# A change to a kernel

A Trainium2 kernel in Tile. Each change is traced through the code before it is run; then its result is given, and at the end why.

## The inputs

From the reference program:

~~~python
D_MODEL = 2048
BATCH = 1
SEQ = 256
DEPTH = 1
N_MEM = 256
HG_HEADS = 16
HG_KDIM = 128
HG_VDIM = 128
D_HG = HG_HEADS * HG_KDIM
D_HG_V = HG_HEADS * HG_VDIM
M2_HEADS = 32
M2_HEADDIM = 64
D_M2 = M2_HEADS * M2_HEADDIM
M2_GROUPS = 8
M2_DSTATE = 128
M2_CONV = 4
D_XBC = D_M2 + 2 * M2_GROUPS * M2_DSTATE
CHUNK = 64
XA_HEADS = 4
XA_HEADDIM = D_MODEL // XA_HEADS
D_FF = 5632
FFN_CONV = 3
NORM_EPS = 1e-6
M2_NORM_EPS = 1e-5
LB_FLOOR = 1e-30
IN_SPLITS = (D_HG, D_HG, D_HG_V, D_HG_V, D_M2, D_XBC, M2_HEADS, D_MODEL, D_MODEL)
N_IN = D_HG + D_HG + D_HG_V + D_HG_V + D_M2 + D_XBC + M2_HEADS + D_MODEL + D_MODEL
kernel_name = "hybrid_hgrn2_mamba2_gated_xattn_convglu"
_drawn_inputs = setup_inputs
def setup_inputs(seed: int = 0) -> dict:
    key = jax.random.key(seed)
    ks = jax.random.split(key, 32)
    L = DEPTH
    f32 = jnp.float32
    def nrm(k, shape, scale):
        return jax.random.normal(k, shape, f32) * scale
    dt0 = jnp.exp(jax.random.uniform(ks[8], (L, M2_HEADS), f32) * (math.log(0.1) - math.log(0.001))
                  + math.log(0.001))
    return {
        "x": nrm(ks[0], (BATCH, SEQ, D_MODEL), 1.0),
        "mem": nrm(ks[1], (BATCH, N_MEM, D_MODEL), 1.0),
        "mix_norm_g": 1.0 + nrm(ks[2], (L, D_MODEL), 0.02),
        "w_in": nrm(ks[3], (L, D_MODEL, N_IN), D_MODEL ** -0.5),
        "hg_lb_logits": 1.0 + nrm(ks[4], (L, D_HG), 0.3),
        "hg_norm_g": 1.0 + nrm(ks[5], (L, D_HG_V), 0.02),
        "m2_conv_w": nrm(ks[6], (L, M2_CONV, D_XBC), M2_CONV ** -0.5),
        "m2_conv_b": nrm(ks[7], (L, D_XBC), 0.02),
        "m2_dt_bias": dt0 + jnp.log(-jnp.expm1(-dt0)),
        "m2_A_log": jnp.log(jax.random.uniform(ks[9], (L, M2_HEADS), f32, 1.0, 16.0)),
        "m2_D": 1.0 + nrm(ks[10], (L, M2_HEADS), 0.1),
        "m2_norm_g": 1.0 + nrm(ks[11], (L, D_M2), 0.02),
        "w_branch_hg": nrm(ks[12], (L, D_HG_V, D_MODEL), D_HG_V ** -0.5),
        "w_branch_m2": nrm(ks[13], (L, D_M2, D_MODEL), D_M2 ** -0.5),
        "w_out": nrm(ks[14], (L, D_MODEL, D_MODEL), D_MODEL ** -0.5),
        "mem_norm_g": 1.0 + nrm(ks[15], (D_MODEL,), 0.02),
        "xa_norm_g": 1.0 + nrm(ks[16], (L, D_MODEL), 0.02),
        "xa_wq": nrm(ks[17], (L, D_MODEL, D_MODEL), D_MODEL ** -0.5),
        "xa_wkv": nrm(ks[18], (L, D_MODEL, 2 * D_MODEL), D_MODEL ** -0.5),
        "xa_wo": nrm(ks[19], (L, D_MODEL, D_MODEL), D_MODEL ** -0.5),
        "ffn_norm_g": 1.0 + nrm(ks[20], (L, D_MODEL), 0.02),
        "ffn_w_up": nrm(ks[21], (L, D_MODEL, 2 * D_FF), D_MODEL ** -0.5),
        "ffn_conv_w": nrm(ks[22], (L, FFN_CONV, D_FF), FFN_CONV ** -0.5),
        "ffn_conv_b": nrm(ks[23], (L, D_FF), 0.02),
        "ffn_w_down": nrm(ks[24], (L, D_FF, D_MODEL), D_FF ** -0.5),
        "final_norm_g": 1.0 + nrm(ks[25], (D_MODEL,), 0.02),
    }
def setup_inputs(seed=0):
    import zlib
    import numpy as np
    out = dict(_drawn_inputs(seed))
    spreads = {}
    factors = {'hg_norm_g': 5.746,
     'm2_conv_b': 4.096,
     'm2_norm_g': 6.069,
     'mem_norm_g': 8.0,
     'xa_norm_g': 8.0,
     'ffn_norm_g': 4.325,
     'ffn_conv_b': 6.233,
     'final_norm_g': 2.725}
    for name, (base, spread) in spreads.items():
        noise = np.random.default_rng([zlib.crc32(name.encode()), seed]).standard_normal(out[name].shape)
        drawn = base * np.exp(spread * noise) if base else spread * noise
        out[name] = __import__('jax').numpy.asarray(drawn.astype(out[name].dtype))
    for name, factor in factors.items():
        out[name] = (out[name] * factor).astype(out[name].dtype)
    return out
~~~

## The kernel

This version passes the check below. Parts that the changes do not touch are left out, as marked.

~~~python
from contextlib import ExitStack
import numpy as np
import concourse.bass as bass
import concourse.tile as tile
from concourse import mybir
from concourse._compat import with_exitstack
F32 = mybir.dt.float32
F32R = mybir.dt.float32r
I32 = mybir.dt.int32
U8 = mybir.dt.uint8
AF = mybir.ActivationFunctionType
ALU = mybir.AluOpType
# ... lines 13 to 15 left out
P = 128
T = 256
D = 2048
# ... lines 19 to 26 left out
LEVELS = (1, 2, 4, 8, 16, 32, 64)
PCOLS = {}
# ... lines 29 to 37 left out
NS = 6
# ... lines 39 to 46 left out
def down_steps(half):
# ... lines 48 to 51 left out
    for s, ordinary in enumerate((2, 1, 1, 1, 1, 1, 1, 1, 1) if half else (4, 2, 2, 2, 2, 1, 1)):
        steps += [(False, rest.pop(0)) for _ in range(ordinary)] + [(True, s)]
# ... lines 54 to 57 left out
def hybrid_trunk(ctx, tc, xT, memT, par, cst, msk, w_k0, w_ka, w_va, w_h0, w_hg, w_hv, w_hog, w_ghg, w_bhg, w_dt,
                 w_z, w_m2, w_gm2, w_gm2g, w_bm2g, w_bm2, w_out, w_q, w_o, w_up, w_ut, w_dn, fin_g, x_rows, outT):
    nc = tc.nc
    V, S, G, PE = nc.vector, nc.scalar, nc.gpsimd, nc.tensor
    cp = ctx.enter_context(tc.tile_pool(name="cp", bufs=1))
    dp = ctx.enter_context(tc.tile_pool(name="dp", bufs=1, space=DRAM))
    big = ctx.enter_context(tc.tile_pool(name="big", bufs=1))
    wp = ctx.enter_context(tc.tile_pool(name="wp", bufs=3))
    pj = ctx.enter_context(tc.tile_pool(name="pj", bufs=4, space=PSUM))
    pl = ctx.enter_context(tc.tile_pool(name="pl", bufs=2, space=PSUM))
    pm_ = ctx.enter_context(tc.tile_pool(name="pmisc", bufs=2, space=PSUM))
# ... lines 69 to 73 left out
    order = [w_ka[n] for n in range(KD - NS)]
    sums = set()
    def grouped(w, at=3):
        sums.update(len(order) + i for i, (seven, _) in enumerate(group_steps(at)) if seven)
        return [w[i] for i in range(KD // 2)]
    order += grouped(w_h0, 4)
    for h in range(1, HEADS, 2):
        order += [w_hg[h - 1 + i // 2, i % 2] for i in range(4)]
        q = h // 4 + 1
        tok = w_ghg[h % 4 // 2] if q == HEADS // 4 else w_hog[q - 1] if h % 4 == 1 else w_hv[q - 1]
        order += [tok[i] for i in range(4)]
    order += [w_dt[0]] + [w_z[0, i] for i in range(4)] + [w_m2[0, i] for i in range(4)]
    for c in range(4):
        order += [w_ghg[c, i] for i in range(4) if c >= 2] + [w_bhg[c, i] for i in range(4)]
    for g in range(1, GROUPS):
        order += [w_z[g // 2, i] for i in range(4) if g % 2 == 0] + [w_m2[g, i] for i in range(4)]
    order += [w_gm2[c, i] for c in range(2) for i in range(4)]
    order += grouped(w_gm2g)
    order += grouped(w_bm2g)
    order += [w_bm2[c, i] for c in range(2) for i in range(4)]
    for w, between in ((w_out, [w_q[n] for n in range(KD)] + [w_va[g, i] for g in range(4) for i in range(4)]),
                       (w_o, [])):
        order += grouped(w)
        order += [w[n] for n in range(KD // 2, KD)] + between
    for p in range(FG):
        order += grouped(w_up[p])
    order += [w_ut[c, i] for c in range(KF - 4 * FG) for i in range(2)]
    order += [w_dn[i, j] for i in range(2) for j in range(KF // 2)]
    sums |= {len(order) - KF + KF // 2 * i + j for i in range(2)
             for j, (seven, _) in enumerate(down_steps(i)) if seven}
# ... lines 104 to 106 left out
    state = {"issued": 0, "used": 0, "order": None}
    def halves(w, c, d, table=None):
# ... lines 109 to 111 left out
        if c == a:
            hi = wp.tile([P, 1024], F32R, name="hi", bufs=WB)
            lo = wp.tile([P, 1024], F32R, name="lo", bufs=WB)
            parts.append((a, b, hi, lo))
        _, _, hi, lo = parts[-1]
# ... lines 117 to 122 left out
        lows[state["issued"] - 1] = high, V.tensor_tensor(out=lo[:, c - a:d - a], in0=raw[:, c:d],
                               in1=hi[:, c - a:d - a].bitcast(F32), op=ALU.subtract)
    def fetch(pool=wp, name="raw", bufs=3):
        src = order[state["issued"]]
        state["issued"] += 1
        w = (pool.tile([P, 2048], F32, name=name, bufs=bufs), src.shape[1], [])
        return src, w
    def issue():
        seven = state["issued"] in sums
# ... lines 132 to 134 left out
        if seven:
            ready.append(seven_forms(w[0]))
            return
        half = (cols // 256) * 128
        last = state["issued"] == len(order) - KF // 2 + 2
        halves(w, 0, half, "natural_log_exp_and_others" if last else None)
        halves(w, half, cols)
        ready.append(w[2])
    def seven_forms(raw):
        b11, b22, b12, b21 = [raw[:, 512 * i:512 * (i + 1)] for i in range(4)]
        forms = []
        def both(c, d):
# ... lines 147 to 149 left out
            lows[state["issued"] - 1] = high, then(V.tensor_tensor(
                out=lo[:, 0:d - c], in0=raw[:, c:d], in1=hi[:, 0:d - c].bitcast(F32), op=ALU.subtract))
            forms.extend((hi[:, i:i + 512], lo[:, i:i + 512]) for i in range(0, d - c, 512))
# ... lines 153 to 158 left out
        sums(b22, b11, b22, ALU.subtract)
# ... lines 160 to 164 left out
    background = []
    def step():
        pin.append(True)
        for gen in list(background):
            if next(gen, False) is False:
                background.remove(gen)
        pin.pop()
    def drain():
        while background:
            step()
    def pause(n):
        for _ in range(n):
            yield True
    def prefetch(ahead):
        while state["issued"] < min(state["used"] + ahead, len(order)):
            issue()
    def weights():
        with ExitStack() as queued:
            if state["order"]:
                traced = nc.cur_bb.bb.instructions
                n = len(traced)
                high, low = lows[state["used"] + 1]
                with tc.issue_after(high.ins), tc.issue_after(low.ins):
                    step()
                for ins in traced[n:]:
                    if state["order"] == "strict" and ins.engine in (V.engine, S.engine):
# ... lines 191 to 194 left out
        state["used"] += 1
        parts = ready.pop(0)
        return parts if state["used"] - 1 in sums else viewer(parts)
    def viewer(parts):
        def view(j, width):
            for a, b, hi, lo in parts:
                if a <= j * width < b:
                    o = j * width - a
                    return hi[:, o:o + width], lo[:, o:o + width]
        return view
    def hl_run(ps, parts, first, last, low_first=False):
        n = len(parts) - 1
        if low_first:
            for i, (_, wl, hl) in enumerate(parts):
                mm(ps[:, 0:T], lhsT=wl, rhs=hl[:, 0:T], start=first and i == 0, stop=False,
                   skip_group_check=True)
            for i, (wh, _, hl) in enumerate(parts):
                mm(ps, lhsT=wh, rhs=hl, start=False, stop=last and i == n, skip_group_check=True)
            return
        for i, (wh, _, hl) in enumerate(parts):
            mm(ps, lhsT=wh, rhs=hl, start=first and i == 0, stop=False)
        for i, (_, wl, hl) in enumerate(parts):
# ... lines 217 to 219 left out
    def project(hl, ks=range(KD), odd=0):
        w = weights()
        ps = pj.tile([P, 512], F32, name="proj")
        mm_run(ps, w, [(j, hl[:, k, :]) for j, k in enumerate(ks)], True, True, state["used"] % 2 == odd)
        return ps
    def project_tok(hl):
        ps = [pj.tile([P, 512], F32, name="proj") for _ in range(2)]
# ... lines 227 to 238 left out
    def join(pool, ps, out):
        tmp = pool.tile([P, T], F32, name="jt", bufs=2)
        S.copy(out=tmp, in_=ps[:, T:2 * T])
        V.tensor_tensor(out=out, in0=ps[:, 0:T], in1=tmp, op=ALU.add)
    def join_add(pool, ps, res, out):
        tmp = pool.tile([P, T], F32, name="jt", bufs=2)
        V.tensor_tensor(out=out, in0=ps[:, 0:T], in1=res, op=ALU.add)
        S.copy(out=tmp, in_=ps[:, T:2 * T])
        V.tensor_tensor(out=out, in0=out, in1=tmp, op=ALU.add)
    def split_scaled(dst, src, g):
        S.activation(out=dst[:, 0:T], in_=src, func=AF.Copy, scale=g)
        V.scalar_tensor_tensor(out=dst[:, T:2 * T], in0=src, scalar=g, in1=dst[:, 0:T].bitcast(F32),
                               op0=ALU.mult, op1=ALU.subtract)
    def split(dst, src):
        S.copy(out=dst[..., 0:T], in_=src)
        V.tensor_tensor(out=dst[..., T:2 * T], in0=src, in1=dst[..., 0:T].bitcast(F32), op=ALU.subtract)
# ... lines 255 to 264 left out
    def row_rsqrt(pool, out, acc):
        ps = pm_.tile([P, 512], F32, name="misc")
        mm(ps[:, 0:T], lhsT=ones, rhs=acc, start=True, stop=True)
        rsqrt(out, ps[:, 0:T], 1.0 / D, eps_t)
    def col_rsqrt(out, acc):
        ps = pm_.tile([P, 512], F32, name="misc")
# ... lines 271 to 282 left out
        V.transpose(out=yq, in_=y)
# ... lines 284 to 286 left out
    def split_in_order(dst, yc):
        hi, lo = [dst[:, o:o + T].rearrange("p (q b t) -> p q b t", q=2, t=B) for o in (0, T)]
        S.copy(out=hi, in_=in_order(yc))
        V.tensor_tensor(out=lo, in0=in_order(yc), in1=hi.bitcast(F32), op=ALU.subtract)
# ... lines 291 to 303 left out
    def own_sums(c, own):
        S.copy(out=c[0], in_=own[0])
        V.tensor_tensor(out=c[2], in0=own[2], in1=c[0], op=ALU.subtract)
        V.tensor_tensor(out=c[1], in0=own[1], in1=c[2], op=ALU.add)
        V.tensor_tensor(out=c[2], in0=own[3], in1=c[2], op=ALU.add)
        V.tensor_tensor(out=c[3], in0=own[1], in1=c[2], op=ALU.add)
    def rows_of(t):
        return [t[:, i, :] for i in range(t.shape[1])]
    def differences(tmp, a, d, y):
        V.tensor_tensor(out=tmp[:, 0:2, 0:T], in0=a.bitcast(F32), in1=d.bitcast(F32), op=ALU.add)
        a11, a21, a12, a22 = [tmp[:, i, j * P:(j + 1) * P] for i in range(2) for j in range(2)]
        y1, x2, x4, y3 = y
        for out, p, q in ((y1, a21, a22), (x2, a11, y1), (x4, a12, x2), (y3, a21, a11)):
            V.tensor_tensor(out=out, in0=p, in1=q, op=ALU.subtract)
    def banks():
        return [pj.tile([P, 512], F32, name="proj") for _ in range(4)], \
            [pl.tile([P, 512], F32, name="lev") for _ in range(2)] \
            + [pm_.tile([P, 512], F32, name="misc") for _ in range(2)]
    def forms_of(pieces, u, tmp, four_u):
        differences(tmp, u[:, :, 0:T], u[:, :, T:2 * T], [four_u[:, j, :] for j in range(4)])
        n = 4 // len(pieces)
        for i, x in enumerate(pieces):
            four = four_u[:, n * i:n * i + n, :]
            S.copy(out=x[:, :, 0:P], in_=four)
            V.tensor_tensor(out=x[:, :, P:2 * P], in0=four, in1=x[:, :, 0:P].bitcast(F32), op=ALU.subtract)
    def group_tile(j, u, xu, acc, own, at=3):
# ... lines 330 to 334 left out
        if seven:
            sevens = [q for seven, q in steps if seven]
            x = [block(2 * q, 0), block(2 * q + 1, 0), block(2 * q + 1, 1)] \
                + [(y[:, n, 0:P], y[:, n, P:2 * P]) for y in xu[q] for n in range(y.shape[1])]
# ... lines 339 to 344 left out
    def rows_group(u, xu, acc, own, room, add, keep, chunk, squares):
# ... lines 346 to 349 left out
        def summed():
            own_sums(c, own)
            for b in range(4):
                V.tensor_tensor(out=c[b], in0=c[b], in1=hrs[b], op=ALU.subtract if b == 2 else ALU.add)
            yield True
        def taken():
            yds, ycs = [], []
            for n in range(2):
                yq = room("yq")
                for g in range(2):
                    i = 2 * g + n
                    V.tensor_tensor(out=c[i], in0=acc[i], in1=c[i],
                                    op=ALU.subtract if i == 2 else ALU.add)
                    V.transpose(out=yq.rearrange("p (n q r) -> p q n r", q=2, r=B)[:, g],
                                in_=c[i].rearrange("p (n c) -> p n c", c=B))
                yds.append(to_squares(yq, 16, "o_d"))
            for j in range(4):
# ... lines 367 to 369 left out
                ycs.append(yc)
            yield True
# ... lines 372 to 376 left out
            yield from pause(4)
# ... lines 378 to 380 left out
            yield True
            for k in range(KD // 2):
                chunk(k, ycs[k // 2][:, k % 2, :])
                if k == 3:
                    yield True
# ... lines 386 to 389 left out
        state["order"] = "loose"
        for j in range(KD // 2):
            if j < 4:
                hrs.append(room("hr"))
                G.dma_start(out=hrs[j], in_=of(add, j))
            if group_tile(j, u, xu, acc, own):
                background.append(summed())
        background.append(taken())
    def split_rows(dst, yc, gn):
# ... lines 399 to 401 left out
        for q in range(2):
            hi, lo = [dst[:, o + q * P:o + (q + 1) * P].rearrange("p (b t) -> p b t", t=B)
                      for o in (0, T)]
            V.scalar_tensor_tensor(out=lo, in0=cv[:, q], scalar=gn, in1=hi.bitcast(F32),
                                   op0=ALU.mult, op1=ALU.subtract)
# ... lines 407 to 417 left out
    def pc(name, i=0, n=1):
        o, _ = PCOLS[name]
# ... lines 420 to 425 left out
    h1_d = dp.tile([T, D // 2], F32, name="h1_d")
# ... lines 427 to 432 left out
    with tc.tile_pool(name="st", bufs=1) as st:
# ... lines 434 to 442 left out
        wps = pm_.tile([P, 512], F32, name="misc")
        for _ in range(8):
            mm(wps[:, 0:P], lhsT=ones, rhs=ones, start=True, stop=True)
        pss = [pj.tile([P, 512], F32, name="proj") for _ in range(4)] \
            + [pl.tile([P, 512], F32, name="lev") for _ in range(NS - 4)]
        W = NS * P
        def first_block(k, raw):
# ... lines 450 to 452 left out
            for c, d in ((0, W // 2), (W // 2, W)) if k < 2 else ((0, W),):
                S.copy(out=hi[:, c:d], in_=raw[:, c:d])
                V.tensor_tensor(out=lo[:, c:d], in0=raw[:, c:d], in1=hi[:, c:d].bitcast(F32),
                                op=ALU.subtract)
# ... lines 457 to 462 left out
        for kk in range(KD // 2):
# ... lines 464 to 472 left out
            for i in range(2):
                k = 2 * kk + i
                parts[k] = first_block(k, raw[:, i * W:(i + 1) * W])
                if k < KD - 4:
                    cols = [column(n, k) for n in range(NS)]
                    for n, (wh, _, hl) in enumerate(cols):
                        mm(pss[n], lhsT=wh, rhs=hl, start=k == 0, stop=False)
                    for n, (_, wl, hl) in enumerate(cols):
# ... lines 481 to 484 left out
        def normed(r):
            for k in range(KD):
# ... lines 487 to 490 left out
                if k % 4 == 3 and k < KD - 1:
                    yield True
        keys = {}
        for n in range(KD):
            if n >= 8 and n % 4 == 0:
                y = st.tile([P, 1024], F32, name="raw0", bufs=4)
                for q, ps in enumerate(project_tok(s1)):
# ... lines 498 to 518 left out
            if n == 10:
                row_rsqrt(st, r_xb, xacc)
                background.append(normed(r_xb))
# ... lines 522 to 526 left out
        V.tensor_copy(out=msk_t, in_=mski)
        lb = st.tile([P, 4, KD], F32, name="lb")
        V.tensor_tensor(out=lb[:, 0], in0=pc("lb", 0, KD), in1=pc("lb", 0, KD), op=ALU.subtract)
        S.activation(out=lb[:, 0], in_=lb[:, 0], func=AF.Exp)
        V.reciprocal(out=lb[:, 1], in_=lb[:, 0])
        V.tensor_tensor(out=lb[:, 0], in0=lb[:, 0], in1=lb[:, 1], op=ALU.mult)
        V.tensor_tensor(out=lb[:, 1], in0=lb[:, 0], in1=lb[:, 0], op=ALU.subtract)
        qsc = cp.tile([P, KD], F32, name="qsc")
        V.tensor_scalar(out=qsc, in0=lb[:, 1], scalar1=-(P ** -0.5), scalar2=P ** -0.5,
                        op0=ALU.mult, op1=ALU.add)
        V.tensor_scalar(out=lb[:, 2], in0=lb[:, 1], scalar1=1e-30, scalar2=2.0 ** 60,
                        op0=ALU.max, op1=ALU.mult)
# ... lines 539 to 541 left out
        V.tensor_scalar(out=lnl, in0=lb[:, 3], scalar1=-60.0 * LN2, scalar2=None, op0=ALU.add)
        V.tensor_scalar(out=nlnl, in0=lnl, scalar1=-1.0, scalar2=None, op0=ALU.mult)
    pm = big.tile([P, 2, D], F32, name="h")
    mx = ctx.enter_context(ExitStack())
    mp = mx.enter_context(tc.tile_pool(name="mp", bufs=1))
# ... lines 547 to 563 left out
    def hg_gates():
        ps = project_tok(s2)
        w = mp.tile([P, 2, 512], F32, name="sz", bufs=2)
# ... lines 567 to 573 left out
        V.tensor_tensor(out=sg, in0=sg, in1=w, op=ALU.add)
        S.activation(out=sg, in_=sg, func=AF.Exp, scale=-1.0)
        return sg
    def hg_project(h):
        ps = project(s2)
        kq = mp.tile([P, 2, T], F32, name="kq", bufs=2)
        tmp = mp.tile([P, T], F32, name="jt", bufs=2)
        S.activation(out=tmp, in_=ps[:, T:2 * T], func=AF.Copy, scale=qsc[:, h:h + 1])
        V.scalar_tensor_tensor(out=kq[:, 1, :], in0=ps[:, 0:T], scalar=qsc[:, h:h + 1], in1=tmp,
                               op0=ALU.mult, op1=ALU.add)
        ps = project(s2)
        zz = mp.tile([P, 1, T], F32, name="sz", bufs=2)
# ... lines 586 to 592 left out
    def hg_scan(h, kq, zz, v, sg):
        hv = slice((h % 4) * P, (h % 4 + 1) * P)
        yield from pause(2 * (h % 2))
# ... lines 596 to 600 left out
        V.tensor_scalar(out=lf, in0=zz[:, 0, :], scalar1=lnl[:, h:h + 1], scalar2=0.0,
                        op0=ALU.max, op1=ALU.min)
        V.tensor_tensor(out=lf, in0=lf, in1=w[:, 0, :], op=ALU.subtract)
        V.tensor_tensor(out=lf, in0=lf, in1=w[:, 1, :], op=ALU.add)
        bb = mp.tile([P, 2, T], F32, name="bb", bufs=1)
        V.tensor_tensor_scan(out=bb[:, 1, :], data0=smask, data1=lf, initial=0.0,
                             op0=ALU.mult, op1=ALU.add)
        S.mul(out=bb[:, 0, :], in_=bb[:, 1, :], mul=-1.0)
        t = mp.tile([P, T], F32, name="t", bufs=1)
        V.scalar_tensor_tensor(out=t, in0=zz[:, 0, :], scalar=0.0, in1=w[:, 0, :],
                               op0=ALU.max, op1=ALU.add)
# ... lines 612 to 617 left out
        lev = {hw: e[i // 3][:, i % 3, :] for i, hw in enumerate(LEVELS[1:])}
        for j in range(2):
            for hw in LEVELS[1 + 3 * j:4 + 3 * j]:
                nb = T // (2 * hw)
                V.tensor_tensor(out=lev[hw].rearrange("p (n c i) -> p n c i", c=2, i=hw),
                                in0=free(bb, 0, [(2 * hw, nb), (T + hw, 2), (1, hw)]),
                                in1=free(bb, hw - 1, [(2 * hw, nb), (T, 2), (0, hw)]),
                                op=ALU.subtract)
# ... lines 626 to 629 left out
        yield True
        V.tensor_tensor(out=q1, in0=q1, in1=free(kq, T + 1, [(B, T // B), (2, B // 2)]), op=ALU.mult)
        for hw in LEVELS[1:]:
            nb = T // (2 * hw)
            ev = lev[hw].rearrange("p (n c i) -> p n c i", c=2, i=hw)
# ... lines 635 to 637 left out
        V.tensor_tensor(out=ecv, in0=ecv, in1=free(kq, 0, [(T + P, 2), (1, P)]), op=ALU.mult)
        yield from pause(2)
        a = ab[h % 2]
        lp = pl.tile([P, 512], F32, name="lev")
        ep = pl.tile([P, 512], F32, name="lev")
# ... lines 643 to 646 left out
        for g in range(2):
            t0 = g * P
            mm(lp[g * 2 * B:(g + 1) * 2 * B, o64:o64 + 2 * B],
                      lhsT=lev[64][:, t0:t0 + 2 * B], rhs=lev[64][:, t0 + 2 * B:t0 + 4 * B],
                      start=True, stop=True)
        for g in range(2):
            for s0 in (0, 2 * B):
                t0 = g * P + s0
                mm(lp[s0:s0 + B, o32 + g * B:o32 + (g + 1) * B], lhsT=lev[32][:, t0:t0 + B],
                          rhs=lev[32][:, t0 + B:t0 + 2 * B], start=True, stop=True)
        for g in range(2):
# ... lines 658 to 661 left out
            for i, hw in enumerate(LEVELS[1:SMALL]):
                o = 2 * W1 + (2 * i + g) * B
                for blk in range(P // B):
                    t0 = g * P + blk * B
                    mm(lp[blk * B:(blk + 1) * B, o:o + B], lhsT=lev[hw][:, t0:t0 + B],
                              rhs=lev[hw][:, t0:t0 + B], start=True, stop=True)
# ... lines 668 to 670 left out
        V.tensor_tensor(out=sm, in0=l0[:, :, 0:B], in1=free(eyeb, 0, [(0, 2), (1, B)]), op=ALU.mult)
        V.copy_predicated(out=sm[:, :, 1:B:2], mask=free(msk_t, 1, [(0, 2), (2, B // 2)]),
                          data=l0[:, :, B:W1])
# ... lines 674 to 687 left out
        yield from pause(4)
        ps = pm_.tile([P, 512], F32, name="misc")
# ... lines 690 to 695 left out
        V.tensor_tensor(out=yv, in0=pv, in1=sg[:, :, hv].rearrange("p g (b c) -> p g b c", c=B),
                        op=ALU.mult)
# ... lines 698 to 706 left out
        yield from pause(4)
        split_turned(yh[:, h, :], yc, pc("hg_g", h))
    yh = big.tile([P, KD, 512], F32R, name="s1")
    def own_first(c, own):
        own_sums(c, own)
        yield True
    def first_values_and_gates():
        xu = [[mp.tile([P, 4, 256], F32R, name=name, bufs=2)] for name in ("vc", "sg")]
        for i, x in enumerate(xu):
            tmp, four_u = [mp.tile([P, 3, T], F32, name=f"e{j}", bufs=1) for j in range(2)]
            forms_of(x, s2[:, 2 * i:2 * i + 2, :], tmp,
                     four_u[:, 0:2, :].rearrange("p a (j t) -> p (a j) t", t=P))
        own, acc = banks()
        c = [mp.tile([P, 512], F32, name=name, bufs=2) for name in ("yq", "yq", "yc", "yc")]
        state["order"] = "loose"
        for j in range(KD // 2):
            if group_tile(j, s2, xu, acc, own, 4):
                background.append(own_first(c, own))
        state["order"] = None
        v = mp.tile([P, 2, 512], F32, name="vc", bufs=2)
        sg = mp.tile([P, 2, 512], F32, name="sg", bufs=2)
        for n, t in ((0, v), (1, sg)):
            for g in range(2):
                i = 2 * g + n
                V.tensor_tensor(out=t[:, g, :], in0=acc[i], in1=c[i],
                                op=ALU.subtract if i == 2 else ALU.add)
        w = mp.tile([P, 2, 512], F32, name="sz", bufs=2)
# ... lines 734 to 738 left out
    for h in range(HEADS):
        background.append(hg_scan(h, *hg_project(h), vs[h // 4], sgs[h // 4]))
        if h % 2 and h // 4 + 1 == HEADS // 4:
            c = h % 4 // 2
            for g, ps in enumerate(project_tok(s2)):
                S.copy(out=pm[:, g, c * 512:(c + 1) * 512], in_=ps)
        elif h % 4 == 1:
            sgs.append(hg_gates())
        elif h % 4 == 3:
            vs.append(hg_values())
    dt_tok = mp.tile([P, 2, 32, 2], F32, name="dt_tok", bufs=1)
    cum_tok = mp.tile([P, 2, 32], F32, name="cum_tok", bufs=1)
    def m2_dt():
# ... lines 752 to 755 left out
        V.tensor_scalar(out=raw[0:32], in0=raw[0:32], scalar1=pc("dtb")[0:32], scalar2=None,
                        op0=ALU.add)
        w = mp.tile([P, T], F32, name="lf", bufs=1)
        softplus_neg_abs(raw[0:32], w[0:32])
        V.scalar_tensor_tensor(out=raw[0:32], in0=raw[0:32], scalar=0.0, in1=w[0:32],
                               op0=ALU.max, op1=ALU.add)
        an = mp.tile([P, 1], F32, name="an", bufs=1)
        S.activation(out=an[0:32], in_=pc("alog")[0:32], func=AF.Exp)
        V.tensor_scalar(out=w[0:32], in0=raw[0:32], scalar1=an[0:32], scalar2=-1.0,
                        op0=ALU.mult, op1=ALU.mult)
        one = mp.tile([P, T], F32, name="jt", bufs=2)
        V.memset(one[0:32], 1.0)
        V.tensor_tensor_scan(out=cum[0:32], data0=one[0:32], data1=w[0:32], initial=0.0,
                             op0=ALU.mult, op1=ALU.add)
        nc.sync.dma_start(out=cum_d, in_=cum[0:32])
        background.append(m2_dt_rows(raw, cum))
    def m2_dt_rows(raw, cum):
        yield from pause(2)
        ps = pm_.tile([P, 512], F32, name="misc")
# ... lines 775 to 779 left out
        V.tensor_copy(out=dt_tok, in_=free(ps, 0, [(32, 2), (1, 32), (0, 2)]))
        V.tensor_copy(out=cum_tok, in_=ps[:, 64:128].rearrange("p (g h) -> p g h", g=2))
    def m2_chunk(g, i):
        return 2 * g + i if i < 2 else (16 + g if i == 2 else 24 + g)
    def m2_gates():
        zt = mp.tile([P, 2, 512], F32, name="sg", bufs=2)
        for q, ps in enumerate(project_tok(s2)):
            S.copy(out=zt[:, q, :], in_=ps)
        return zt
    def m2_project(g):
        sz = mp.tile([P, 4, T], F32, name="sz", bufs=2)
        cb = mp.tile([P, 4, T], F32, name="vc", bufs=2)
        nc.sync.dma_start(out=cb, in_=cum_d[4 * g:4 * g + 4, :].partition_broadcast(P))
        for i in range(4):
# ... lines 794 to 797 left out
            o = sz[:, i, :]
# ... lines 799 to 804 left out
        return sz, cb
    def m2_scan(g, sz, cb, zt):
        yield from pause(1 + 2 * (g % 2) if g else 0)
# ... lines 808 to 810 left out
        ins = S.activation(out=sz[:, 2:4, :], in_=sz[:, 2:4, :], func=AF.Silu)
        if g == 0:
            then(ins)
        then(S.activation(out=xv, in_=sz[:, 0:2, :].rearrange("p i (m t) -> p i m t", t=B),
# ... lines 815 to 821 left out
        yield from pause(2)
# ... lines 823 to 832 left out
        yield from pause(2)
        bm, cm = sz[:, 2, :], sz[:, 3, :]
        ps = pm_.tile([P, 512], F32, name="misc")
# ... lines 836 to 838 left out
        own = [(2 * P, 2), (1, P)]
        V.tensor_tensor(out=free(cbm, 0, own), in0=free(ps, 0, own),
                        in1=free(tri, 0, [(0, 2), (1, P)]), op=ALU.mult)
# ... lines 842 to 850 left out
        yield True
        yp = pm_.tile([P, 512], F32, name="misc")
# ... lines 853 to 868 left out
        yield from pause(4 if g + 1 < GROUPS else 3)
# ... lines 870 to 876 left out
                in0=yt[:, q, :].rearrange("p (b i c) -> p b i c", i=2, c=B),
                in1=zt[:, q, z0:z0 + T].rearrange("p (b i c) -> p b i c", i=2, c=B), op=ALU.mult)
            S.activation(out=yt[:, q, :].rearrange("p (n c) -> p n c", c=B), in_=yv[:, q],
                         func=AF.Square, accum_out=r[:, q:q + 1])
        rsqrt(r[:, 2:4], r[:, 0:2], 1.0 / T, eps2_t)
        for q in range(2):
            V.tensor_scalar(out=yv[:, q], in0=yv[:, q], scalar1=r[:, 2 + q:3 + q], scalar2=None,
                            op0=ALU.mult)
        yd = turned(mp, y, T // B, "x_d")
        yc = mp.tile([P, 2, T], F32, name="yc", bufs=2)
        G.dma_start(out=yc, in_=yd.rearrange("(i p) t -> p i t", p=P))
        yield from pause(4 if g + 1 < GROUPS else 3)
        for i in range(2):
            split_rows(ym[:, 2 * g + i, :], yc[:, i, :], pc("m2_g", 2 * g + i))
    def gate(name="sz"):
        ps = project_tok(s2)
        sg = mp.tile([P, 2, 512], F32, name=name, bufs=2)
        for g in range(2):
            S.activation(out=sg[:, g, :], in_=ps[g], func=AF.Sigmoid)
        return sg
    m2_dt()
    zt = m2_gates()
    scan = m2_scan(0, *m2_project(0), zt)
    for c in range(4):
        o = pm[:, :, c * 512:(c + 1) * 512]
        if c < 2:
            sg = o
            tc.keep_in_program_order(S.activation(out=o, in_=o, func=AF.Sigmoid))
        else:
            sg = gate()
        if c == 3:
            background.append(scan)
        ps = project_tok(yh)
        for g in range(2):
            V.tensor_tensor(out=o[:, g, :], in0=ps[g], in1=sg[:, g, :], op=ALU.mult)
    ym = big.tile([P, KD, 512], F32R, name="s1")
    for g in range(1, GROUPS):
        if g % 2 == 0:
            zt = m2_gates()
        background.append(m2_scan(g, *m2_project(g), zt))
    def turn_off(c, y):
        yqs, back = ([("w", 1), ("ql", 1)], ("kq", 2)) if c == 1 else ([("yq", 2)] * 2, ("yc", 2))
        ycs = []
        for yd in [turned(mp, y[:, 2 * T * j:2 * T * (j + 1)], T // B, "x_d", yqs[j]) for j in range(2)]:
            yc = mp.tile([P, 2, T], F32, name=back[0], bufs=back[1])
            G.dma_start(out=yc, in_=yd.rearrange("(i p) t -> p i t", p=P))
            ycs.append(yc)
        yield from pause(3)
        for j in range(2):
            for i in range(2):
                split_in_order(mg[:, 4 * c + 2 * j + i, :], ycs[j][:, i, :])
    def summed_own(c, own):
        own_sums(c, own)
        yield True
    def two_chunks(u, xu, acc, own, c, into, view=lambda x: x):
        state["order"] = "loose"
# ... lines 933 to 944 stand in the diff
    for i, x in enumerate(xu):
        forms_of(x, s2[:, 2 * i:2 * i + 2, :], gs[0][:, 0, :].rearrange("p (a t) -> p a t", a=2),
                 gs[0][:, 1, :].rearrange("p (j t) -> p j t", j=4))
    pjs = [pj.tile([P, 512], F32, name="proj") for _ in range(4)]
    lev = [pl.tile([P, 512], F32, name="lev") for _ in range(2)]
    misc = [pm_.tile([P, 512], F32, name="misc") for _ in range(2)]
    two_chunks(s2, xu, pjs[:2] + lev, pjs[2:] + misc, [gs[n][:, g, :] for g in range(2) for n in range(2)],
               lambda n, g, x: S.activation(out=x, in_=x, func=AF.Sigmoid))
    sgs += gs
    mg = big.tile([P, KD, 512], F32R, name="s2")
# ... lines 955 to 964 stand in the diff
    def product(n, g, x):
        V.tensor_tensor(out=x, in0=x, in1=blocks(sgs[n][:, g, :]), op=ALU.mult)
        V.tensor_tensor(out=x, in0=x, in1=blocks(pm[:, g, n * 512:(n + 1) * 512]), op=ALU.add)
        if g:
            background.append(turn_off(n, ys[n]))
    yv = [y.rearrange("p (n q c) -> p q n c", q=2, c=B) for y in ys]
    def blocks(x):
        return x.rearrange("p (n c) -> p n c", c=B)
    two_chunks(ym, xu, pjs[2:] + misc, pjs[:2] + lev, [yv[n][:, g] for g in range(2) for n in range(2)],
               product, blocks)
    for c in range(2, 4):
        if c == 3:
            xu = [[mp.tile([P, 4, 256], F32R, name="sz", bufs=2)] for _ in range(2)]
            for i, x in enumerate(xu):
                tmp, four_u = [mp.tile([P, 3, T], F32, name=f"e{j}", bufs=1) for j in range(2)]
                forms_of(x, mg[:, 2 * i:2 * i + 2, :], tmp,
                         four_u[:, 0:2, :].rearrange("p a (j t) -> p (a j) t", t=P))
        ps = project_tok(ym)
        sg = sgs[c]
        y = mp.tile([P, 4 * T], F32, name="vc", bufs=2)
        for g in range(2):
            V.tensor_tensor(out=sg[:, g, :], in0=ps[g], in1=sg[:, g, :], op=ALU.mult)
            o = pm[:, g, c * 512:(c + 1) * 512]
            V.tensor_tensor(out=y.rearrange("p (n q c) -> p q n c", q=2, c=B)[:, g],
                            in0=o.rearrange("p (n c) -> p n c", c=B),
                            in1=sg[:, g, :].rearrange("p (n c) -> p n c", c=B), op=ALU.add)
        background.append(turn_off(c, y))
    h1 = big.tile([P, KD, T], F32, name="h")
    u2 = big.tile([P, KD, 512], F32R, name="s1")
    acc = mp.tile([P, T], F32, name="lf", bufs=1)
    def out_chunk(n, yc):
        split_rows(u2[:, n, :], yc, pc("xa_g", n))
    ycs = ["yq", "yq", "yc", "yc"]
    hrn = [("kq", 2), ("kq", 2), ("w", 1), ("bb", 1)]
    def out_room(what):
        if what == "c":
            return [t for _ in range(2) for t in rows_of(mp.tile([P, 2, 512], F32, name="vc", bufs=2))]
        if what == "hr":
            name, bufs = hrn.pop(0)
            return mp.tile([P, 512], F32, name=name, bufs=bufs)
        if what == "yq":
            return mp.tile([P, 1024], F32, name="sg", bufs=2)
        if what == "yc":
            return mp.tile([P, 2, T], F32, name=ycs.pop(0), bufs=2)
        return mp.tile([P, 4], F32, name="rt", bufs=2)
    def split_banks():
        return [pl.tile([P, 512], F32, name="lev") for _ in range(2)], \
            [pm_.tile([P, 512], F32, name="misc") for _ in range(2)]
    lev, misc = split_banks()
    own = [pj.tile([P, 512], F32, name="proj") for _ in range(4)]
    rows_group(mg, xu, lev + misc, own, out_room, x_rows, h1_d, out_chunk, acc)
    for n in range(KD // 2, KD):
        if n % 2 == 0:
            xr = mp.tile([P, 2, T], F32, name=("w", "bb")[n // 2 % 2], bufs=1)
            nc.sync.dma_start(out=xr, in_=xT[:, n:n + 2, :])
        ps = project(mg, odd=0 if n > KD // 2 else 2)
        join_add(mp, ps, xr[:, n % 2, :], h1[:, n, :])
        split_scaled(u2[:, n, :], h1[:, n, :], pc("xa_g", n))
        if n == KD // 2:
            S.activation(out=acc, in_=h1[:, n, :], func=AF.Square)
        else:
            sq = mp.tile([P, T], F32, name=("t", "ec")[n % 2], bufs=1)
            S.activation(out=sq, in_=h1[:, n, :], func=AF.Square)
            V.tensor_tensor(out=acc, in0=acc, in1=sq, op=ALU.add)
    drain()
    state["order"] = None
    col_rsqrt(r_qc, acc)
    V.tensor_scalar(out=qs_c, in0=r_qc, scalar1=512.0 ** -0.5, scalar2=None, op0=ALU.mult)
    mx.close()
    xp = ctx.enter_context(ExitStack())
    ap = xp.enter_context(tc.tile_pool(name="ap", bufs=1))
    m2s = big.tile([P, KD, 512], F32R, name="s2")
    pTs, pcs = [], []
    def attend(h, qT, kT):
        yield True
        y = ap.tile([P, 2 * T], F32, name="py", bufs=1)
        yv = y.rearrange("p (n q c) -> p q n c", q=2, c=B)
        for g in range(2):
            ps = pm_.tile([P, 512], F32, name="misc")
            hl_run(ps, [(qT[:, c, g * P:(g + 1) * P], qT[:, c, T + g * P:T + (g + 1) * P],
                         kT[:, c, :]) for c in range(4)], True, True)
            pr = ap.tile([P, T], F32, name="pr", bufs=2)
            join(ap, ps, pr)
            mxv = ap.tile([P, 4], F32, name="mxv", bufs=2)
            V.tensor_reduce(out=mxv[:, 0:1], in_=pr, axis=AX.X, op=ALU.max)
            V.tensor_scalar(out=mxv[:, 1:2], in0=mxv[:, 0:1], scalar1=qs_c[:, g:g + 1],
                            scalar2=-1.0, op0=ALU.mult, op1=ALU.mult)
            S.activation(out=pr, in_=pr, func=AF.Exp, bias=mxv[:, 1:2],
                         scale=qs_c[:, g:g + 1], accum_out=mxv[:, 2:3])
            V.reciprocal(out=mxv[:, 3:4], in_=mxv[:, 2:3])
            V.tensor_scalar(out=yv[:, g], in0=pr.rearrange("p (n c) -> p n c", c=B),
                            scalar1=mxv[:, 3:4], scalar2=None, op0=ALU.mult)
# ... lines 1057 to 1059 left out
        pcs.append(yc)
    def weights_of(h):
# ... lines 1062 to 1064 left out
        pTs.append(pT)
    def first_weights():
        yield from pause(2)
        pTs.append(ap.tile([P, 4, 512], F32R, name="qT", bufs=1))
        weights_of(0)
    def weigh(h, v):
        for c in range(4):
            cs = slice(c * P, (c + 1) * P)
            ps = pm_.tile([P, 512], F32, name="misc")
# ... lines 1074 to 1078 left out
            if c == 1:
                yield True
# ... lines 1081 to 1083 left out
    def memory(k):
# ... lines 1085 to 1088 left out
        if k % 2 and k < KD:
            mr = ap.tile([P, 2, T], F32, name="xr", bufs=2)
            nc.sync.dma_start(out=mr, in_=memT[:, k - 1:k + 1, :])
            mrs.append(mr)
    for h in range(4):
# ... lines 1094 to 1100 left out
        for c in range(4):
# ... lines 1102 to 1107 left out
            for ins in lows[min(state["used"] + 1, state["issued"] - 1)]:
                behind.enter_context(tc.issue_after(ins.ins))
            memory(k)
            if c == 2 and h < 2:
                S.copy(out=kT[:, :, 0:T], in_=kr)
                V.tensor_tensor(out=kT[:, :, T:2 * T], in0=kr, in1=kT[:, :, 0:T].bitcast(F32),
                                op=ALU.subtract)
# ... lines 1115 to 1117 left out
        background.append(attend(h, qT, kT))
# ... lines 1119 to 1121 left out
    background.append(first_weights())
    for h in range(4):
        ps = project_tok(m2s)
        v = ap.tile([P, 4, 512], F32R, name="kH", bufs=2)
        for m in range(2):
            r = r_mc[:, m:m + 1]
            S.activation(out=v[:, 2 * m, :], in_=ps[m], func=AF.Copy, scale=r)
            V.scalar_tensor_tensor(out=v[:, 2 * m + 1, :], in0=ps[m], scalar=r,
                                   in1=v[:, 2 * m, :].bitcast(F32), op0=ALU.mult, op1=ALU.subtract)
        background.append(weigh(h, v))
    drain()
    u3 = big.tile([P, KD, 512], F32R, name="s2")
    acc = ap.tile([P, T], F32, name="acc", bufs=1)
    def hidden_chunk(n, yc):
        split_rows(u3[:, n, :], yc, pc("ffn_g", n))
    def o_room(what):
# ... lines 1138 to 1142 left out
        if what == "yq":
            if not yqs:
                yqs.append(ap.tile([P, 2, 1024], F32, name="kH", bufs=2))
# ... lines 1146 to 1152 left out
    xu = ap.tile([P, 8, 256], F32R, name="qT", bufs=1)
    xu = [[xu[:, 4 * i:4 * i + 4, :]] for i in range(2)]
    for i, x in enumerate(xu):
        tmp = ap.tile([P, 4, T], F32, name="kr", bufs=1)
        forms_of(x, oh[:, 2 * i:2 * i + 2, :], tmp,
                 tmp[:, 2:4, :].rearrange("p a (j t) -> p (a j) t", t=P))
    lev, misc = split_banks()
    own = [pj.tile([P, 512], F32, name="proj") for _ in range(2)] + misc
    rows_group(oh, xu, lev + [pj.tile([P, 512], F32, name="proj") for _ in range(2)], own, o_room,
               h1_d, rows_d, hidden_chunk, acc)
# ... lines 1163 to 1166 left out
        V.transpose(out=ht, in_=h1[:, n, :])
# ... lines 1168 to 1171 left out
    state["order"] = None
# ... lines 1173 to 1182 left out
    fu = fx.enter_context(tc.tile_pool(name="fu", bufs=1))
# ... lines 1184 to 1195 left out
    def four(p, vd, gd):
        vts, gts = [], []
        for j in range(2):
            for name, d, ts in (("gt", gd, gts), ("vt", vd, vts)):
                t = fu.tile([P, 2, T], F32, name=name, bufs=2)
                G.dma_start(out=t, in_=d[j * T:(j + 1) * T, :].rearrange("(i p) t -> p i t", p=P))
                ts.append(t)
        yield from pause(3)
        late = None
        for i in range(5):
# ... lines 1206 to 1216 left out
            if i < 4:
                yield True
# ... lines 1219 to 1226 left out
    xu = [[fu.tile([P, 4, 256], F32R, name="xu", bufs=1)],
          [hc[:, KD - 2:KD, :].rearrange("p a (b f) -> p (a b) f", f=256)]]
    for s, x in enumerate(xu):
        forms_of(x, u3[:, 2 * s:2 * s + 2, :], c, c[:, 2, :].rearrange("p (j t) -> p j t", j=4))
    def own_later(own, c=c):
        own_sums(rows_of(c), own)
        yield True
    def taken_up(p, acc, c=c):
        d = {}
        for n, name in ((1, "g_d"), (0, "v_d")):
            y = yq[:, 1024 * n:1024 * (n + 1)]
            for g in range(2):
                i = 2 * g + n
                V.tensor_tensor(out=c[:, i, :], in0=acc[i], in1=c[:, i, :],
                                op=ALU.subtract if i == 2 else ALU.add)
# ... lines 1242 to 1245 left out
        yield True
        yield from four(p, d[0], d[1])
    state["order"] = "strict"
    for p in range(FG):
        ps, other = banks()
        acc, own = other[:2] + ps[:2], ps[2:] + other[2:]
        if p % 2:
            acc, own = own, acc
        for j in range(KD // 2):
            if j % 4 == 0:
                residual_rows(2 * p + j // 4)
            if group_tile(j, u3, xu, acc, own):
                background.append(own_later(own))
        background.append(taken_up(p, acc))
# ... lines 1260 to 1262 left out
    state["order"] = "loose"
    for c in range(4 * FG, KF):
# ... lines 1265 to 1267 left out
        V.tensor_tensor(out=g, in0=g, in1=r_f, op=ALU.mult)
# ... lines 1269 to 1271 left out
        up = fu.tile([P, T], F32, name="xu", bufs=1)
        join(fu, ps, up)
        V.tensor_tensor(out=gc, in0=gc, in1=r_f, op=ALU.mult)
        V.tensor_tensor(out=gc, in0=gc, in1=up, op=ALU.mult)
        split(hid[c], gc)
    drain()
    state["order"] = None
    fx.close()
    fd = ctx.enter_context(tc.tile_pool(name="fd", bufs=1))
# ... lines 1281 to 1283 left out
    def input_forms(s):
        k = 2 * s
        tmp = fd.tile([P, 4, 512], F32, name="c")
        a, d = ha[:, k:k + 2, 0:T], ha[:, k:k + 2, T:2 * T]
        y = [tmp[:, 2, j * P:(j + 1) * P] for j in range(4)]
        differences(tmp, a, d, y)
        y3 = y[3]
        three = tmp[:, 2, 0:3 * P].rearrange("p (j t) -> p j t", j=3)
        S.copy(out=xs[:, s, :, 0:P], in_=three)
        V.tensor_tensor(out=xs[:, s, :, P:2 * P], in0=three, in1=xs[:, s, :, 0:P].bitcast(F32),
                        op=ALU.subtract)
        S.copy(out=ha[:, k, P:T], in_=y3)
        V.tensor_tensor(out=ha[:, k, T + P:2 * T], in0=y3, in1=ha[:, k, P:T].bitcast(F32),
                        op=ALU.subtract)
# ... lines 1298 to 1301 left out
    for i in range(2):
        steps = down_steps(i)
        acc, own = banks()
        if i == 0:
            acc, own = own, acc
        for j, (seven, q) in enumerate(steps):
            if i == 1 and 8 <= j < 12:
                o = first[:, j - 8, :]
                with tc.issue_after(lows[state["used"] + 1][1].ins):
# ... lines 1311 to 1347 left out
            if seven and q == NST[i] - 1:
# ... lines 1349 to 1351 left out
                for b in range(4):
# ... lines 1353 to 1355 left out
                    V.tensor_tensor(out=c[:, b, :], in0=c[:, b, :], in1=hr,
                                    op=ALU.subtract if b == 2 else ALU.add)
        if i == 0:
            for b in range(4):
                g, n = b // 2, b % 2
                V.tensor_tensor(out=c[:, b, :], in0=acc[b], in1=c[:, b, :],
                                op=ALU.subtract if b == 2 else ALU.add)
# ... lines 1363 to 1368 left out
    for b, c0, c1, slot in ((0, 0, 512, 2), (1, 0, 512, 3), (2, 0, 512, 2), (3, 0, 256, 3),
# ... lines 1370 to 1373 left out
        then(V.tensor_tensor(out=o, in0=ps, in1=o, op=ALU.subtract if b == 2 else ALU.add))
        then(S.activation(out=ps, in_=o, func=AF.Square, accum_out=ss[:, g, slot:slot + 1]))
        then(V.tensor_tensor(out=two[:, b, c0:c1], in0=o, in1=gr[:, n * 512 + c0:n * 512 + c1],
                             op=ALU.mult))
# ... lines 1378 to 1413 left out
def _layout(inp):
# ... lines 1415 to 1470 left out
    return {
# ... lines 1472 to 1484 left out
        "x_rows": np.ascontiguousarray(np.asarray(inp["x"], f).reshape(T, D)[:, :D // 2]),
    }
def kernel(**inputs):
    import concourse.bacc as _bacc
    from concourse.bass_utils import run_bass_kernel_spmd as _run
# ... lines 1490 to 1492 left out
    for name, a in arrays.items():
        feed[f"in_{name}"] = np.ascontiguousarray(a)
        args.append(nc.dram_tensor(f"in_{name}", a.shape, mybir.dt.from_np(a.dtype),
# ... lines 1496 to 1501 left out
~~~

## The check

Each version is built for the chip and then run in the instruction-level simulator with its race detector on. The run must end, and the outputs must be finite and agree with the reference within bounds. A version can fail by a data race, a semaphore race, a deadlock, NaN or inf, wrong values, a read of memory that it has not written, or a refusal by the build. The simulator fills memory that was never written with NaN and refuses most reads of bytes that still belong to an earlier tile. Tile gives a tile its slot at its first write; tiles of one tag take their slots in the order in which the code first writes them, while other ready work may be reordered; a deadlock over slots is found when the kernel is built.

## Change 1, to the kernel above

~~~diff
--- before.py
+++ after.py
@@ -933,12 +933,21 @@
         for j in range(KD // 2):
             if group_tile(j, u, xu, acc, own):
                 background.append(summed_own(c, [view(x) for x in own]))
-        state["order"] = None
-        for n in range(2):
-            for g in range(2):
-                i = 2 * g + n
-                V.tensor_tensor(out=c[i], in0=view(acc[i]), in1=c[i], op=ALU.subtract if i == 2 else ALU.add)
-                into(n, g, c[i])
+        def merged():
+            for n in range(2):
+                for g in range(2):
+                    i = 2 * g + n
+                    V.tensor_tensor(out=c[i], in0=view(acc[i]), in1=c[i], op=ALU.subtract if i == 2 else ALU.add)
+                    into(n, g, c[i])
+                yield True
+        background.append(merged())
+    def formed(xu, u):
+        yield True
+        for i, x in enumerate(xu):
+            tmp, four_u = [mp.tile([P, 3, T], F32, name=f"e{j}", bufs=1) for j in range(2)]
+            forms_of(x, u[:, 2 * i:2 * i + 2, :], tmp,
+                     four_u[:, 0:2, :].rearrange("p a (j t) -> p (a j) t", t=P))
+            yield True
     sgs = [gate() for _ in range(2)]
     xu = [[mp.tile([P, 4, 256], F32R, name="vc", bufs=2)] for _ in range(2)]
     gs = [mp.tile([P, 2, 512], F32, name="sg", bufs=2) for _ in range(2)]
@@ -955,10 +964,7 @@
     ys = [mp.tile([P, 4 * T], F32, name="vc", bufs=2) for _ in range(2)]
     xu = [[mp.tile([P, 2, 256], F32R, name="kq", bufs=2) for _ in range(2)],
           [mp.tile([P, 2, 256], F32R, name=name, bufs=1) for name in ("w", "ql")]]
-    for i, x in enumerate(xu):
-        tmp, four_u = [mp.tile([P, 3, T], F32, name=f"e{j}", bufs=1) for j in range(2)]
-        forms_of(x, ym[:, 2 * i:2 * i + 2, :], tmp,
-                 four_u[:, 0:2, :].rearrange("p a (j t) -> p (a j) t", t=P))
+    background.append(formed(xu, ym))
     pjs = [pj.tile([P, 512], F32, name="proj") for _ in range(4)]
     lev = [pl.tile([P, 512], F32, name="lev") for _ in range(2)]
     misc = [pm_.tile([P, 512], F32, name="misc") for _ in range(2)]
~~~

### Trace

1. Hunks in order.
 - Hunk 1a, `two_chunks`: removes `state["order"] = None` and the immediate loop over `c[i]`. It puts the loop in generator `merged()`, which has one yield per `n`. Touched: four PSUM banks of `acc`, the four views in `c`, `into`.
 - Hunk 1b: new generator `formed(xu, u)`, writing `e0`, `e1` (pool `mp`, bufs=1) and `xu`, reading `u[:, 0:4]`.
 - Hunk 2: the immediate forms of `ym` become `background.append(formed(xu, ym))`. Tags of `xu`: `kq`, `w`, `ql`.

2. The clock for both generators is `step()`. It does `for gen in list(background)` and `next(gen, False)` once for each. The list is copied, so a generator appended inside a step first runs in the following step. `weights()` calls `step()` once when `state["order"]` is set. The rest of `weights()` (191 to 194) is left out, as are the bodies of `group_tile` and `project_tok`. The order list gives one weight tile per `weights()`: eight for `grouped(...)`, and four per token chunk, as in `[w_bm2[c, i] for c in range(2) for i in range(4)]`.

3. Is the first `merged()` in time for its banks? It is appended after the eight tiles of call 1, so it runs at j=0 (n=0) and j=1 (n=1) of call 2. `summed_own` was appended before it; `own_sums` fills `c` first. Call 1 has acc = `pjs[:2] + lev` and own = `pjs[2:] + misc`. Call 2 takes acc from new `pjs[2:] + misc` and own from new `pjs[:2] + lev`. Ordinary tiles of call 2 can use the two pj slots and two misc slots that the old `own` gave up. The old acc banks are needed only when the new own is first written, at a seven tile. With `at=3` that looks like the fourth tile, after both merges. `group_steps` itself is left out, so the exact index is read from its default only.

4. Do the closures keep their values? `acc`, `c`, `view` and `into` are locals of `two_chunks`, one set per call. The module-level loop variable `c` of `for c in range(2, 4)` is a different name. `product` looks up `sgs`, `pm`, `ys` late; none is rebound before the second merge. `pm` loses its slot to `h1` only at n=8 of the later loop. This suspicion closes on those scopes.

5. Is `formed` in time for call 2? At j=0 it yields only. At j=1 it writes `xu[0]` through `e0`/`e1`, at j=2 it writes `xu[1]`. The seven tile at j=3 reads `xu[0]`, and the later one `xu[1]`. `ym[:, 0:4]` came from groups 0 and 1, long before. Operands are the removed lines' operands, legal for ScalarE and VectorE, in SBUF. The two uses of `e0`/`e1` are consecutive complete lifetimes. It fits, on the same reading of `at=3`.

6. The order state: call 1 now leaves "loose" in force until call 2, which sets it anyway. Call 2 leaves it in force over `project_tok(ym)` for c=2 and c=3, up to `rows_group`, which sets "loose" too. `lows[state["used"] + 1]` must exist there. `project(mg, ...)` already works in this state after `rows_group`, so one-tile lookups outside a group are supported by code visible. The order of issue is only constrained further. No printed line closes a cycle here.

7. Now the second `merged()`, whose `into` is `product`. At g=1 `product` does `background.append(turn_off(n, ys[n]))`. Question: when does `turn_off(0, ...)` now write `mg`? Before the change, both `turn_off` generators were in `background` before the c=2 `project_tok`. Let s1 to s4 be that call's four steps. In `turn_off`, the first `next` does the turns and DMAs and stops at the first yield of `pause(3)`: s1. The second yield is s2, the third s3, and at s4 `split_in_order(mg[:, 4 * c + 2 * j + i, :], ...)` runs. So chunks 0 to 3 were written at s4.

8. After the change:
 - s1: `merged` runs n=0: product for g=0 and g=1, which appends `turn_off(0)`. The copied list does not contain it.
 - s2: `merged` runs n=1 and appends `turn_off(1)`; `turn_off(0)` reaches its first yield.
 - s3: second yield of `turn_off(0)`; first of `turn_off(1)`.
 - s4: third yield of `turn_off(0)`.
 - s5: splits into `mg[:, 0..3]`.
 - s6: splits into `mg[:, 4..7]`.
 Step s5 belongs to the `project_tok(ym)` of c=3.

9. Who reads those chunks first? At the top of c=3, before its `project_tok`, stands `if c == 3:` with `forms_of(x, mg[:, 2 * i:2 * i + 2, :], tmp, ...)`. For i=0 that is chunks 0 and 1, for i=1 chunks 2 and 3. `forms_of` calls `differences`, which adds `u[:, :, 0:T]` and `u[:, :, T:2 * T]`. This is traced after s4 and before s5. Nothing between calls `step()` or `drain()`: the c=2 body after `project_tok` holds only four `tensor_tensor` and an append.

10. Has anything else written `mg` by then? It is `big.tile(..., name="s2")`, made after call 1, and the printed writers are the `split_in_order` lines of `turn_off`. So at this read the tile has had no write at all. Dependencies are tracked in traced order, so the read is not made to wait for the later split; that split becomes a write after the read. The tile gets its slot at first write, and the bytes of tag `s2` were last those of the old `s2`.

11. Could an extra step save it? Only if the unseen part of `weights()` steps twice in the loose state, or `project_tok` calls it more than four times. The queue length of four tiles speaks against the second. The old schedule, with splits at exactly s4, agrees with one step each.

12. Remaining places. `turn_off(1)` finishes at s6, before `rows_group` reads chunks 4 to 7. `turn_off(2)` starts at s5 and splits at s8, still in c=3. `turn_off(1)` first writes its `w` and `ql` turns at s3, after call 2 has read `xu`. These hold.

13. Weighing: the one-step delay of `turn_off(0)` puts the first write of `mg` behind the forms that read it, on every schedule, because it is fixed in the traced order. The banks and the `xu` forms appear sound. The forecast is a read of a tile not yet written, holding no data or the earlier tile's; NaN or wrong numbers would only be its consequence.

Verdict before the run: it reads memory that it has not written, or goes out of bounds (chance of passing: 8 in 100).

### Result

The version read memory that it had not written, or went out of bounds.

~~~text
RuntimeError: Attempt to read data for sbuf tensor s2_10549 (id: 1532) accessed memory that's potentially conflicting with
  - s2_76 (line 408, id: 7)
~~~

## Trying a fix

Step 10 found it: `s2_10549` is `mg`, read by the c=3 `forms_of` before any split, and `s2_76` is the earlier tile. The reads must follow s5. Appended at c=3, `formed(xu, mg)` yields at s5, then forms both groups at s6 and s7.

~~~diff
--- before.py
+++ after.py
@@ -982,8 +982,5 @@
         if c == 3:
             xu = [[mp.tile([P, 4, 256], F32R, name="sz", bufs=2)] for _ in range(2)]
-            for i, x in enumerate(xu):
-                tmp, four_u = [mp.tile([P, 3, T], F32, name=f"e{j}", bufs=1) for j in range(2)]
-                forms_of(x, mg[:, 2 * i:2 * i + 2, :], tmp,
-                         four_u[:, 0:2, :].rearrange("p a (j t) -> p (a j) t", t=P))
+            background.append(formed(xu, mg))
         ps = project_tok(ym)
         sg = sgs[c]
~~~

`turn_off(0)` writes chunks 0 to 3 at s5, and the forms read them at s6 and s7, before `rows_group` starts. The two `sz` slots are free after the products at s1 and s2; `e0` and `e1` are used in turn. The forms now carry `issue_after` edges, and the left-out bodies of `weights` and `group_tile` could still hide a cycle or another early read. Both seem unlikely, so a pass is expected. Chance of passing: 86 in 100.

The patched version passed the check.

The run confirms that the new order passes; it was not run on a chip. The patch cures the fault: the forms now follow the splits in traced order. `merged()` and `formed(xu, ym)` stay, and only the place of the `mg` forms at the head of c=3 is given up. The steps s5 to s7 assume one `step()` per weight tile and four per `project_tok`, partly on left-out lines. No other printed place needs the same mend.

## Why change 1 failed

The rule comes from the code and the stated check: a read traced before its tile's first write has nothing to wait for. Before the change, both `turn_off` generators were queued before the c=2 projection, which kept the splits ahead of the immediate forms. A chip would go wrong too (not run): the instruction order itself takes old bytes as `mg` and forms wrong products.

The trace in hindsight. Steps 7 to 10 decided it: the one-step delay, the split in step s5 and the read after s4 all recount correctly. The result settles step 10's point that the bytes still belonged to the older `s2`.

Step 4 is false in "The module-level loop variable": that `c` is a local of `hybrid_trunk`. Its conclusion stands, since `merged` closes over the `c` of `two_chunks`.

Steps 3 and 5 place the seven tile at the fourth tile from the default `at=3` alone, with `group_steps` left out. Steps 6 and 11 rest on unseen lines of `weights()` and `project_tok`. The patched version keeps `merged()`, `formed(xu, ym)` and the loose order, so those doubts did not make it fail. The trace named no second fault.

To carry over. When immediate code is moved into a background generator, recount the step at which it, and each generator that it appends, writes its tiles, and compare that step with every read of those tiles, whether immediate or in another generator.
